# A change to a kernel

A Trainium2 kernel in raw Bass. Each change is traced through the code before it is run; then its result is given, and at the end why.

## The inputs

From the reference program:

~~~python
D_MODEL = 1024
BATCH = 1
SEQ = 128
DEPTH = 2
DEC_BATCH = 1
DEC_SEQ = 512
PAST_LEN = 128
GRID_W = 64
HEAD_DIM = 64
N_DIR = 2
ATT_WIDTH = 3 * D_MODEL // 8
ATT_HEADS = ATT_WIDTH // HEAD_DIM
ATT_KV_HEADS = 2
ATT_GROUP = ATT_HEADS // ATT_KV_HEADS
KV_WIDTH = ATT_KV_HEADS * HEAD_DIM
WINDOW = 128
ATT_BLOCK = 128
ATT_SCALE = HEAD_DIM ** -0.5
ROPE_BASE = 10000.0
SSD_WIDTH = 3 * D_MODEL // 8
SSD_HEADS = SSD_WIDTH // HEAD_DIM
SSD_STATE = 64
SSD_GROUPS = 2
SSD_CONV = 5
SSD_CHUNK = 128
SSD_CONV_CH = SSD_WIDTH + 2 * SSD_GROUPS * SSD_STATE
RWKV_WIDTH = D_MODEL // 4
RWKV_HEADS = RWKV_WIDTH // HEAD_DIM
RWKV_W_RANK = 64
RWKV_A_RANK = 64
RWKV_G_RANK = 128
RWKV_COLS = 3 * RWKV_WIDTH + RWKV_W_RANK + RWKV_A_RANK + RWKV_G_RANK
RWKV_GN_EPS = 64e-5
RWKV_SPLITS = (RWKV_WIDTH, 2 * RWKV_WIDTH, 3 * RWKV_WIDTH, 3 * RWKV_WIDTH + RWKV_W_RANK, 3 * RWKV_WIDTH + RWKV_W_RANK + RWKV_A_RANK)
IN_COLS = sum(IN_SIZES)
DEEPNORM_ALPHA = (2 * DEPTH) ** 0.25
~~~

The reference program's inputs, by name, type and shape:

~~~text
x_prompt: float32 [1, 128, 1024]
x_sample: float32 [1, 512, 1024]
cache_k: float32 [1, 2, 128, 2, 64]
cache_v: float32 [1, 2, 128, 2, 64]
state_ssd: float32 [1, 2, 2, 6, 64, 64]
state_rwkv: float32 [1, 2, 2, 4, 64, 64]
c: float32 [1, 1024]
c_ctx: float32 [1024]
w_mod: float32 [2, 1024, 6144]
b_mod: float32 [2, 6144]
w_in: float32 [2, 1024, 2700]
w_out: float32 [2, 1024, 1024]
attn_sink: float32 [2, 6]
ssd_conv_w: float32 [2, 5, 640]
ssd_conv_b: float32 [2, 640]
ssd_dt_bias: float32 [2, 2, 6]
ssd_a_log: float32 [2, 2, 6]
ssd_d: float32 [2, 6]
ssd_norm_w: float32 [2, 384]
rwkv_mu: float32 [2, 1024]
rwkv_w0: float32 [2, 2, 256]
rwkv_w_up: float32 [2, 2, 64, 256]
rwkv_a0: float32 [2, 2, 256]
rwkv_a_up: float32 [2, 2, 64, 256]
rwkv_g_up: float32 [2, 128, 256]
rwkv_k_k: float32 [2, 256]
rwkv_k_a: float32 [2, 256]
rwkv_r_k: float32 [2, 4, 64]
rwkv_gn_w: float32 [2, 256]
rwkv_gn_b: float32 [2, 256]
ln1_w: float32 [2, 1024]
ln1_b: float32 [2, 1024]
ln2_w: float32 [2, 1024]
ln2_b: float32 [2, 1024]
ffn_w_in: float32 [2, 1024, 5632]
ffn_w_out: float32 [2, 2816, 1024]
~~~

## The kernel

This version passes the check below. Parts that the changes do not touch are left out, as marked.

~~~python
from contextlib import ExitStack
import numpy as np
import concourse.bass as bass
import concourse.mybir as mybir
ALU = mybir.AluOpType
ACT = mybir.ActivationFunctionType
F32 = mybir.dt.float32
AX = mybir.AxisListType
P = 128
D = 1024
KT = D // P
DEPTH = 2
CTX = 128
LAT = 512
TOK = CTX + LAT
NCH = TOK // P
GRID_W = 64
HD = 64
ROPE_BASE = 10000.0
ATT_H = 6
ATT_T = 3
SSD_H = 6
RW_H = 4
CONV = 5
FFN_T = 22
ALPHA = (2 * DEPTH) ** 0.25
LN_EPS = 1e-5
GN_EPS = 64e-5
SCALE = HD ** -0.5
NEG_BIG = -1e30
DECAY = float(np.exp(np.float32(-0.5)))
TQ, TK_, TV, TZ, TX, TB, TC, TR, TKK, TVV, TWA, TG = 0, 3, 4, 5, 8, 11, 12, 13, 15, 17, 19, 20
N_IN = 21
PW = TOK + 6
CTX0, LAT0 = 2, CTX + 4
SLOT = 8 * 256
RING = 4
MOD_T = 48
MOD_SLOTS = 24
MOD_FIRST = 8
IN_SLOTS, OUT_SLOTS, UP_SLOTS, DOWN_PAIRS, DOWN_PARTS = 11, 4, FFN_T, 4, 3
MOD_AFTER_IN = [2, 2, 2, 2, 2, 1, 1, 1, 1, 1, 1]
assert sum(MOD_AFTER_IN) == MOD_SLOTS - MOD_FIRST
VEC = {}
# ... lines 45 to 50 left out
NVEC = _n
CON = {}
# ... lines 53 to 58 left out
NCON = _n
NROW = ATT_H + 4 * SSD_H
N_SMALL = 7
def stream_order():
    order = [("mod", 0, i) for i in range(MOD_FIRST)]
    for l in range(DEPTH):
        m = MOD_FIRST
        for i in range(IN_SLOTS):
            order.append(("in", l, i))
            for _ in range(MOD_AFTER_IN[i]):
                order.append(("mod", l, m))
                m += 1
        order += [("out", l, i) for i in range(OUT_SLOTS)]
        for i in range(UP_SLOTS):
            order.append(("up", l, i))
            if l + 1 < DEPTH and i % 2 == 0 and i // 2 < MOD_FIRST:
                order.append(("mod", l + 1, i // 2))
        order += [("down", l, i) for i in range(DOWN_PAIRS * DOWN_PARTS)]
    return order
SCR_SIZE = 12200
def place(*sizes):
    at, out = 0, {}
    for name, size in sizes:
        out[name] = at
        at += size
    assert at <= SCR_SIZE, at
    return out
SA_ = place(("vt", 640), ("e", 2048), ("et", 2048), ("osb", 384), ("rot", 1024), ("nm", 30), ("mx", 30),
            ("sum", 30), ("es", 30), ("den", 30), ("nms", 30))
SS_ = place(("xb", 2560), ("cs0", 384), ("cs", 1536), ("sp", 1920), ("ea", 768), ("g", 1536), ("cbm", 512),
            ("xd", 768), ("t1", 768), ("y", 384), ("small", 900))
SR_ = place(("ar", 2560), ("gb", 2048), ("gk", 2048), ("m", 1024), ("mt", 1024), ("x", 1024),
            ("tok", 1024), ("s", 256), ("s0", 256), ("small", 160))
ST_ = place(("ar", 2560), ("sw", 2560), ("sa", 2560), ("kk", 1280), ("l", 640), ("t1", 640), ("t2", 640),
            ("kd", 1280))
class Track:
    def __init__(self, eng, own):
        self.eng, self.own_sem, self.count, self.last = eng, own, {}, None
    def sig(self, ins, sem):
        ins.then_inc(sem, 1)
        self.count[id(sem)] = self.count.get(id(sem), 0) + 1
        self.last = (sem, self.count[id(sem)])
    def own(self, ins):
        self.sig(ins, self.own_sem)
    def hold(self):
        self.eng.wait_ge(*self.last)
def build(nc, stream, xin, consts, conds, bmods, vecs, rows, kctx, vctx, lora, gup, ssd0, rwkv0,
          y_out, k_out, v_out, ssd_out, rwkv_out):
    ctx = ExitStack()
    with ctx:
        def sb(name, shape):
            return ctx.enter_context(nc.sbuf_tensor(name, shape, F32))
        def sem(name):
            return ctx.enter_context(nc.semaphore(name))
        xt = sb("xt", [P, KT, TOK])
        h = sb("h", [P, KT, TOK])
        mix = h
        proj = sb("proj", [P, N_IN + 1, PW])
        ring = sb("ring", [P, RING, KT, 256])
        con = sb("con", [P, NCON])
        vc = sb("vc", [P, NVEC])
        bm = sb("bm", [P, DEPTH, MOD_T])
        row = sb("row", [P, NROW + ATT_H])
# ... lines 122 to 124 left out
        gu = sb("gu", [P, 256])
        mod = sb("mod", [P, MOD_T, 2])
        cond = sb("cond", [P, KT, 2])
        dtr = sb("dtr", [P, NCH, 12])
        t2 = sb("t2", [P, 2, TOK])
        rstd = sb("rstd", [P, TOK])
        mus = sb("mus", [P, 24])
        dec = sb("dec", [P, 2, 4, NCH])
        init_rw = sb("init_rw", [P, 256])
        fin_rw = sb("fin_rw", [P, 256])
        scr = sb("scr", [P, SCR_SIZE])
        ps = ctx.enter_context(nc.psum_tensor("ps", [P, 8, 512], F32))
        psf = ps[:].rearrange("p b n -> p (b n)")
        pflat = proj[:].rearrange("p t n -> p (t n)")
        def C(name, n=P, j=0):
            a = CON[name] + j * n
            return con[:, a:a + n]
        def V(name, j=0, n=1):
            return vc[:, VEC[name] + j:VEC[name] + j + n]
        def pair(i):
            return psf[:, 1024 * i + 384:1024 * i + 1024]
        def bank(i, n=512, a=0):
            return ps[:, i, a:a + n]
        def S(where, name, n, a=0):
            a = where[name] + a
            return scr[:, a:a + n]
        def T(t):
            return proj[:, t, 0:TOK]
        def ch(t, c):
            return proj[:, t, P * c:P * c + P]
# ... lines 155 to 157 left out
        s_slot = [sem(f"s_slot{i}") for i in range(RING)]
# ... lines 159 to 165 left out
        s_bar = sem("s_bar")
        s_dense = sem("s_dense")
        s_free = [sem("s_free_a"), sem("s_free_a2"), sem("s_free_v")]
        s_cond = sem("s_cond")
        s_modps = sem("s_modps")
        s_mod = sem("s_mod")
        s_h = sem("s_h")
        s_res = sem("s_res")
# ... lines 174 to 272 left out
        order = stream_order()
        NS = len(order)
        D_IN, D_OUT, D_UP, D_DOWN = 0, 22, 30, 74
        N_DENSE = 82
        N_BAR = 6
        def barrier(eng, tr, n):
            tr.hold()
            eng.sem_inc(s_bar, 1)
            eng.wait_ge(s_bar, 4 * (n + 1))
        def freed(n):
            l, i = divmod(n, N_DENSE)
            if n % 2 == 0:
                return s_free[0], n // 2 + 1
            if D_UP <= i < D_DOWN:
                return s_free[2], l * FFN_T + (i - D_UP) // 2 + 1
            return s_free[1], (N_DENSE // 2 - FFN_T) * l + (i // 2 if i < D_UP else i // 2 - FFN_T) + 1
        def wait_pair_free(eng, n):
            if n >= 2:
                eng.wait_ge(*freed(n - 2))
        def padded(i):
            return TX <= i < N_IN
        RW_UNITS = [(d, hp) for d in range(2) for hp in range(2)]
        def op_blocks(which, d, hp):
# ... lines 296 to 301 left out
        VTOK = pflat[:, TKK * PW:TKK * PW + 1280].rearrange("p (c n) -> p c n", c=NCH)
        OTOK = pflat[:, TR * PW:TR * PW + 1280].rearrange("p (c n) -> p c n", c=NCH)
        def s0(d, hp):
            return S(SR_, "s0", HD, HD * (2 * d + hp))
        def lv_(d):
            return t2[:, d, 0:512]
        def xs(which, n, a):
            return S(SR_, "x", n, 512 * which + a)
# ... lines 310 to 313 left out
        def inv_count(l, i, d, j, turned):
            base = 22 * (NCH * l + i)
            return base + (20 + d + 1 if j == 6 else 4 * (j - 1) + 2 * d + turned + 1)
        used_by, tiles, mods, parts = [], 0, 0, 0
        for kind, l, i in order:
            if kind == "mod":
                mods += 1
                used_by.append((s_modps, mods))
            elif kind == "down":
                used_by.append((s_dense, N_DENSE * l + D_DOWN + 2 * (i // DOWN_PARTS) + 2))
            else:
                first = {"in": D_IN, "out": D_OUT, "up": D_UP}[kind]
                used_by.append((s_dense, N_DENSE * l + first + 2 * i + 2))
        block = ctx.enter_context(nc.Block())
        @block.sync
        def _(sp):
# ... lines 330 to 345 left out
        def _(pe):
            tr = Track(pe, s_pe)
            mm = nc.tensor.matmul
            slot = [0]
            nbar = [0]
            def bar():
                barrier(pe, tr, nbar[0])
                nbar[0] += 1
            def take():
                n = slot[0]
                slot[0] += 1
                pe.wait_ge(s_slot[n % RING], 16 * (n // RING + 1))
                return ring[:, n % RING]
            def tp(out, in_):
                return nc.tensor.transpose(out, in_, C("ident"))
            def mod_slot(l, i):
                w = take()
                if i == 0:
                    if l:
                        pe.wait_ge(s_mod, 2 * l)
                for j in range(2):
                    for k in range(KT):
                        a = 2 * (2 * i + j)
                        ins = mm(bank(4, 2, a), w[:, k, P * j:P * j + P], cond[:, k, :],
                                 start=(k == 0), stop=(k == KT - 1))
                tr.sig(ins, s_modps)
            def dense(n, parts, rhs, first=None, used=()):
                wait_pair_free(pe, n)
                acc = pair(n % 2)
                ks = [(w, col, k, kk) for w, col, k0, kn in parts for k, kk in
                      ((k0 + q, q) for q in range(kn))]
                for i, (w, col, k, kk) in enumerate(ks):
                    if first is not None:
                        pe.wait_ge(s_h, first + k + 1)
                    for a, b in ((CTX, TOK), (0, CTX)):
                        ins = mm(acc[:, a:b], w[:, kk, col:col + P], rhs(k)[:, a:b],
                                 start=(i == 0), stop=(i == len(ks) - 1))
                tr.sig(ins, s_dense)
            pe.wait_ge(s_const, 48)
            pe.wait_ge(s_cond, 1)
            for i in range(MOD_FIRST):
                mod_slot(0, i)
            def norm(n):
                for k in range(KT):
                    pe.wait_ge(s_res, KT * n + k + 1)
                    for a, b in ((CTX, TOK), (0, CTX)):
                        ins = mm(pair(2)[:, a:b], C("ones"), xt[:, k, a:b], start=(k == 0),
                                 stop=(k == KT - 1))
                tr.sig(ins, s_mu)
                for k in range(KT):
                    pe.wait_ge(s_sq, KT * n + k + 1)
                    for a, b in ((CTX, TOK), (0, CTX)):
                        ins = mm(pair(3)[:, a:b], C("ones"), t2[:, k % 2, a:b], start=(k == 0),
                                 stop=(k == KT - 1))
                    tr.sig(ins, s_var)
# ... lines 401 to 700 left out
            for l in range(DEPTH):
                base = N_DENSE * l
                m = MOD_FIRST
                for i in range(IN_SLOTS):
                    w = take()
                    for j in range(2):
                        t = 2 * i + j
                        if t < N_IN:
                            dense(base + t, [(w, P * j, 0, KT)], lambda k: h[:, k, :],
                                  first=(2 * l * KT if t == 0 else None))
                        else:
                            wait_pair_free(pe, base + t)
                            for c in range(NCH):
                                for k in range(KT):
                                    ins = mm(psf[:, 1024 + 12 * c:1024 + 12 * c + 12],
                                             h[:, k, P * c:P * c + P], w[:, k, P:P + 12],
                                             start=(k == 0), stop=(k == KT - 1))
                            tr.sig(ins, s_dense)
                    for _ in range(MOD_AFTER_IN[i]):
                        mod_slot(l, m)
# ... lines 721 to 728 left out
                rwkv_scan(l)
                bar()
                for i in range(OUT_SLOTS):
                    w = take()
                    for j in range(2):
                        dense(base + D_OUT + 2 * i + j, [(w, P * j, 0, KT)], lambda k: mix[:, k, :])
                norm(2 * l)
                for i in range(UP_SLOTS):
                    w = take()
                    for j in range(2):
                        dense(base + D_UP + 2 * i + j, [(w, P * j, 0, KT)], lambda k: h[:, k, :],
                              first=((2 * l + 1) * KT if i == 0 and j == 0 else None))
                    if l + 1 < DEPTH and i % 2 == 0 and i // 2 < MOD_FIRST:
                        mod_slot(l + 1, i // 2)
                pe.wait_ge(s_free[2], FFN_T * (l + 1))
                for i in range(DOWN_PAIRS):
                    ws = [take() for _ in range(DOWN_PARTS)]
                    for j in range(2):
                        parts = [(w, P * j, 8 * q, min(8, FFN_T - 8 * q)) for q, w in enumerate(ws)]
                        dense(base + D_DOWN + 2 * i + j, parts, lambda k: T(k))
                norm(2 * l + 1)
                bar()
        @block.scalar
        def _(act):
            tr = Track(act, s_act)
            nbar = [0]
            def bar():
                barrier(act, tr, nbar[0])
                nbar[0] += 1
            def A(out, in_, f, bias=0.0, scale=1.0, **kw):
                return nc.scalar.activation(out, in_, f, bias=bias, scale=scale, **kw)
            def evict(n, out):
                act.wait_ge(s_dense, n + 1)
                acc = pair(n % 2)
                if out is None:
                    return acc
                i = n % N_DENSE
                if padded(i):
                    tr.own(nc.scalar.copy(proj[:, i, CTX0:CTX0 + CTX], acc[:, 0:CTX]))
                    ins = nc.scalar.copy(proj[:, i, LAT0:LAT0 + LAT], acc[:, CTX:TOK])
                else:
                    ins = nc.scalar.copy(out, acc)
                tr.sig(ins, s_free[n % 2])
            def modulate(group, k, which):
                sh, sc = (0, 8) if which == 0 else (24, 32)
                for c, (a, b) in enumerate(((CTX, TOK), (0, CTX))):
                    cc = 1 - c
                    ins = A(h[:, k, a:b], xt[:, k, a:b], ACT.Identity, bias=mod[:, sh + k, cc:cc + 1],
                            scale=mod[:, sc + k, cc:cc + 1])
                    if c == 0:
                        tr.own(ins)
                tr.sig(ins, s_h)
            def gated(n, k, gate, group):
                act.wait_ge(s_dense, n + 1)
                g = KT * group + k
                if g >= 2:
                    act.wait_ge(s_res, g - 1)
                if k < 2 and group:
                    act.wait_ge(s_var, KT * group)
                acc = pair(n % 2)
                tr.own(A(t2[:, k % 2, CTX:TOK], acc[:, CTX:TOK], ACT.Copy, scale=mod[:, gate + k, 1:2]))
                tr.sig(A(t2[:, k % 2, 0:CTX], acc[:, 0:CTX], ACT.Copy, scale=mod[:, gate + k, 0:1]),
                       s_free[n % 2])
            def norm(group, modulate_next):
                for k in range(KT):
                    act.wait_ge(s_cen, KT * group + k + 1)
                    if k >= 2:
                        act.wait_ge(s_var, KT * group + k - 1)
                    tr.sig(A(t2[:, k % 2], xt[:, k], ACT.Square), s_sq)
                act.wait_ge(s_var, KT * group + KT)
                tr.sig(A(rstd[:], pair(3), ACT.Sqrt, bias=C("eps", 1)), s_std)
                if modulate_next is not None:
                    for k in range(KT):
                        act.wait_ge(s_ln, KT * group + k + 1)
                        modulate(group, k, modulate_next)
            act.wait_ge(s_const, 48)
            tr.sig(A(cond[:], cond[:], ACT.Silu), s_cond)
            act.wait_ge(s_x, 16)
            act.wait_ge(s_mod, 1)
            for k in range(KT):
                modulate(0, k, 0)
            def attention(l):
                act.wait_ge(a_v, l + 1)
                tr.sig(nc.scalar.copy(S(SA_, "vt", 640), psf[:, 0:640]), a_vt)
# ... lines 813 to 888 left out
            def rwkv_features(l):
# ... lines 890 to 908 left out
                for u, (hp, d) in enumerate((hp, d) for hp in range(2) for d in range(2)):
                    i = 2 * d + hp
                    act.wait_ge(r_cum, 4 * l + u + 1)
                    lcol = S(ST_, "l", TOK).rearrange("p (c n) -> p c n", c=NCH)
                    t1 = S(ST_, "t1", TOK).rearrange("p (c n) -> p c n", c=NCH)
                    tt2 = S(ST_, "t2", TOK).rearrange("p (c n) -> p c n", c=NCH)
                    end = P - 1 if d == 0 else 0
                    tr.own(A(dec[:, 0, i], lcol[:, :, HD], ACT.Exp, scale=-DECAY))
                    tr.own(A(dec[:, 1, i], t1[:, :, end], ACT.Exp, scale=-DECAY))
# ... lines 918 to 938 left out
                tr.sig(A(sm, sm, ACT.Sqrt, bias=C("eps", 1, 2), scale=1.0 / HD), r_ostd)
            for l in range(DEPTH):
                base = N_DENSE * l
                for t in range(N_IN):
                    evict(base + t, T(t))
                n = base + N_IN
                act.wait_ge(s_dense, n + 1)
                tr.sig(nc.scalar.copy(dtr[:].rearrange("p c n -> p (c n)"), psf[:, 1024:1084]), s_free[1])
                bar()
                attention(l)
# ... lines 949 to 955 left out
                bar()
                act.wait_ge(s_mod, 2 * l + 2)
                for k in range(KT):
                    gated(base + D_OUT + k, k, 16, 2 * l)
                norm(2 * l, 1)
                for i in range(FFN_T):
                    n = base + D_UP + 2 * i
                    act.wait_ge(s_dense, n + 1)
                    tr.sig(A(T(i), pair(0), ACT.Silu), s_free[0])
                for k in range(KT):
                    gated(base + D_DOWN + k, k, 40, 2 * l + 1)
                if l + 1 < DEPTH:
                    act.wait_ge(s_mod, 2 * (l + 1) + 1)
                norm(2 * l + 1, 0 if l + 1 < DEPTH else None)
                bar()
        @block.vector
        def _(dve):
# ... lines 973 to 975 left out
            def bar():
                barrier(dve, tr, nbar[0])
                nbar[0] += 1
            def own(ins):
                tr.own(ins)
                tr.hold()
            def modulation(l, a, b):
                first = a == 0
                dve.wait_ge(s_modps, MOD_SLOTS * l + (MOD_FIRST if first else MOD_SLOTS))
                own(v.tensor_tensor(mod[:, a:b, :], bank(4, 2 * (b - a), 2 * a).rearrange("p (t c) -> p t c", c=2),
                                    bm[:, l, a:b].unsqueeze(2).broadcast_to([P, b - a, 2]), ALU.add))
                s = (8, 16) if first else (32, 40)
                tr.sig(v.tensor_scalar(mod[:, s[0]:s[1], :], mod[:, s[0]:s[1], :], 1.0, None, ALU.add), s_mod)
            def norm(group, first, w, b):
                for k in range(KT):
                    dve.wait_ge(*freed(first + k))
                    tr.sig(v.scalar_tensor_tensor(xt[:, k], xt[:, k], ALPHA, t2[:, k % 2], ALU.mult, ALU.add),
                           s_res)
                dve.wait_ge(s_mu, group + 1)
                for k in range(KT):
                    tr.sig(v.tensor_tensor(xt[:, k], xt[:, k], pair(2), ALU.subtract), s_cen)
                dve.wait_ge(s_std, group + 1)
                own(v.reciprocal(rstd[:], rstd[:]))
                for k in range(KT):
                    own(v.tensor_tensor(xt[:, k], xt[:, k], rstd[:], ALU.mult))
                    tr.sig(v.tensor_scalar(xt[:, k], xt[:, k], V(w, k), V(b, k), ALU.mult, ALU.add), s_ln)
            def attention(l):
                for t in range(4):
                    x = proj[:, TQ + t, CTX:TOK]
                    rot = S(SA_, "rot", LAT, LAT * (t % 2))
# ... lines 1006 to 1063 left out
                def X(a, n=60):
                    return scr[:, sm + a:sm + a + n]
# ... lines 1066 to 1148 left out
                        own(v.tensor_tensor(y, S(SS_, "t1", 384), S(SS_, "t1", 384, 384), ALU.add))
# ... lines 1150 to 1167 left out
            def rwkv_features(l):
# ... lines 1169 to 1177 left out
                        ins = v.scalar_tensor_tensor(T(TR + t)[:, o:o + n], S(ST_, "sw", n, a + f),
                                                     mus[:, 8 + t:9 + t], S(ST_, "kk", n, a + f),
                                                     ALU.mult, ALU.add)
# ... lines 1181 to 1186 left out
                    own(v.tensor_scalar(kk[:, hp], T(TKK + hp), V("kk", hp), None, ALU.mult))
# ... lines 1188 to 1192 left out
                for u, (hp, d) in enumerate((hp, d) for hp in range(2) for d in range(2)):
                    i = 2 * d + hp
                    dve.wait_ge(r_sig, 8 * l + 8)
                    if u:
                        dve.wait_ge(r_exp, 4 * l + u)
                    L, t1, tt2 = (S(ST_, n, TOK) for n in ("l", "t1", "t2"))
                    sw = S(ST_, "sw", TOK, TOK * i)
                    if d == 0:
                        own(v.tensor_tensor_scan(L, C("reset", TOK), sw, 0.0, ALU.mult, ALU.add))
# ... lines 1202 to 1214 left out
                    own(v.tensor_tensor(be, ka, c5(S(ST_, "sa", TOK, TOK * i)), ALU.mult))
# ... lines 1216 to 1307 left out
                    own(v.tensor_tensor(mix[:, 6 + hp], mix[:, 6 + hp], y, ALU.mult))
            dve.wait_ge(s_const, 48)
            modulation(0, 0, 16)
            for l in range(DEPTH):
                modulation(l, 16, MOD_T)
                bar()
                dve.wait_ge(s_small, 16 * N_SMALL * (l + 1))
                attention(l)
# ... lines 1316 to 1319 left out
                bar()
                rwkv_scan(l)
                bar()
                norm(2 * l, N_DENSE * l + D_OUT, "ln1w", "ln1b")
                for i in range(FFN_T):
                    n = N_DENSE * l + D_UP + 2 * i
                    dve.wait_ge(s_dense, n + 2)
                    dve.wait_ge(s_free[0], n // 2 + 1)
                    tr.sig(v.tensor_tensor(T(i), T(i), pair(1), ALU.mult), s_free[2])
                if l + 1 < DEPTH:
                    modulation(l + 1, 0, 16)
                norm(2 * l + 1, N_DENSE * l + D_DOWN, "ln2w", "ln2b")
                bar()
        @block.gpsimd
        def _(pool):
# ... lines 1335 to 1337 left out
            def bar():
                barrier(pool, tr, nbar[0])
                nbar[0] += 1
            def own(ins):
                tr.own(ins)
                tr.hold()
# ... lines 1344 to 1385 left out
                    ins = g_.tensor_tensor(S(SS_, "xd", 384, 384 * d).rearrange("p (h n) -> p h n", h=6),
                                           S(SS_, "xb", 384, 512 * c).rearrange("p (h n) -> p h n", h=6),
                                           scr[:, a:a + 6].unsqueeze(2).broadcast_to([P, 6, HD]), ALU.mult)
# ... lines 1389 to 1395 left out
                    tr.sig(g_.tensor_tensor(S(ST_, "sw", 642, 642 * (t % 2)), proj[:, TR + t, 1:643],
                                            proj[:, TR + t, 3:645], ALU.add), r_sum)
# ... lines 1398 to 1408 left out
                    tr.sig(g_.tensor_tensor(sa, sa, S(ST_, "kk", TOK, TOK * hp), ALU.mult), r_kd)
# ... lines 1410 to 1452 left out
    def put(name, m, j=0):
        c[:, CON[name] + j * m.shape[1]:CON[name] + (j + 1) * m.shape[1]] = m
    i = np.arange(P)
    row, col = i[:, None], i[None, :]
# ... lines 1457 to 1488 left out
def kernel(**inputs):
# ... lines 1490 to 1492 left out
    L = DEPTH
    def cat(parts, axis):
        return np.concatenate(parts, axis=axis)
# ... lines 1496 to 1501 left out
    def columns(a):
        return a.reshape(-1, P).T
# ... lines 1504 to 1517 left out
    order = stream_order()
# ... lines 1519 to 1544 left out
    args = [nc.dram_tensor(k, v.shape, F32, kind="ExternalInput").ap() for k, v in arrays.items()]
    args += [nc.dram_tensor(k, s, F32, kind="ExternalOutput").ap() for k, s in outs.items()]
# ... lines 1547 to 1555 left out
~~~

## The check

Each version is built for the chip and then run in the instruction-level simulator with its race detector on. The run must end, and the outputs must be finite and agree with the reference within bounds. A version can fail by a data race, a semaphore race, a deadlock, NaN or inf, wrong values, a read of memory that it has not written, or a refusal by the build. The simulator fills memory that was never written with NaN and refuses most reads of bytes that still belong to an earlier tile. The race detector takes semaphore waits and drains, with what follows from them, as order. Queue order serves between TensorE's matmuls and transposes, except in the row-tile case below; on another engine it does not order a compute instruction's write after an earlier compute instruction's read, whatever the distance. It also counts as data races, when nothing orders them, two engines on one PSUM bank and 32-partition quadrant, reads included; two matmuls from different row tiles of one tiling mode into one bank and quadrant; and two Pool instructions in which different Q7 cores both read or both write the same 16 partitions, the cores being counted from each operand's start partition. A wait on an engine's compute instruction covers its earlier compute instructions. Most reads of SBUF or PSUM bytes last written under another tensor's name are refused, padding included.

## Change 1, to the kernel above

~~~diff
--- before.py
+++ after.py
@@ -5,6 +5,7 @@
 ALU = mybir.AluOpType
 ACT = mybir.ActivationFunctionType
 F32 = mybir.dt.float32
+F32R = mybir.dt.float32r
 AX = mybir.AxisListType
 P = 128
 D = 1024
@@ -34,7 +35,7 @@
 PW = TOK + 6
 CTX0, LAT0 = 2, CTX + 4
 SLOT = 8 * 256
-RING = 4
+RING = 2
 MOD_T = 48
 MOD_SLOTS = 24
 MOD_FIRST = 8
@@ -59,23 +60,34 @@
 NCON = _n
 NROW = ATT_H + 4 * SSD_H
 N_SMALL = 7
-def stream_order():
-    order = [("mod", 0, i) for i in range(MOD_FIRST)]
+def use_order():
+    use = [("mod", 0, i) for i in range(MOD_FIRST)]
     for l in range(DEPTH):
         m = MOD_FIRST
         for i in range(IN_SLOTS):
-            order.append(("in", l, i))
+            use.append(("in", l, i))
             for _ in range(MOD_AFTER_IN[i]):
-                order.append(("mod", l, m))
+                use.append(("mod", l, m))
                 m += 1
-        order += [("out", l, i) for i in range(OUT_SLOTS)]
+        use += [("out", l, i) for i in range(OUT_SLOTS)]
         for i in range(UP_SLOTS):
-            order.append(("up", l, i))
+            use.append(("up", l, i))
             if l + 1 < DEPTH and i % 2 == 0 and i // 2 < MOD_FIRST:
-                order.append(("mod", l + 1, i // 2))
-        order += [("down", l, i) for i in range(DOWN_PAIRS * DOWN_PARTS)]
+                use.append(("mod", l + 1, i // 2))
+        use += [("down", l, i) for i in range(DOWN_PAIRS * DOWN_PARTS)]
+    return use
+def stream_order():
+    use = use_order()
+    dense = [u for u in use if u[0] != "mod"]
+    order, seen = [], 0
+    for u in use:
+        if u[0] == "mod":
+            order.append(u)
+        else:
+            order += dense[:2] if seen == 0 else dense[seen + 1:seen + 2]
+            seen += 1
     return order
-SCR_SIZE = 12200
+SCR_SIZE = 11776
 def place(*sizes):
     at, out = 0, {}
     for name, size in sizes:
@@ -86,11 +98,14 @@
 SA_ = place(("vt", 640), ("e", 2048), ("et", 2048), ("osb", 384), ("rot", 1024), ("nm", 30), ("mx", 30),
             ("sum", 30), ("es", 30), ("den", 30), ("nms", 30))
 SS_ = place(("xb", 2560), ("cs0", 384), ("cs", 1536), ("sp", 1920), ("ea", 768), ("g", 1536), ("cbm", 512),
-            ("xd", 768), ("t1", 768), ("y", 384), ("small", 900))
+            ("xd", 768), ("t1", 768), ("y", 384), ("small", 640))
 SR_ = place(("ar", 2560), ("gb", 2048), ("gk", 2048), ("m", 1024), ("mt", 1024), ("x", 1024),
             ("tok", 1024), ("s", 256), ("s0", 256), ("small", 160))
-ST_ = place(("ar", 2560), ("sw", 2560), ("sa", 2560), ("kk", 1280), ("l", 640), ("t1", 640), ("t2", 640),
+ST_ = place(("ar", 2560), ("sw", 2560), ("sa", 2560), ("kk", 1280), ("l", 640), ("t1", 640),
             ("kd", 1280))
+ARENA = max(2 * KT * TOK, SCR_SIZE) + 4 * SLOT
+def nc_offset(nc, tensor):
+    return nc.sbuf_base - 4 * ARENA
 class Track:
     def __init__(self, eng, own):
         self.eng, self.own_sem, self.count, self.last = eng, own, {}, None
@@ -110,11 +125,20 @@
             return ctx.enter_context(nc.sbuf_tensor(name, shape, F32))
         def sem(name):
             return ctx.enter_context(nc.semaphore(name))
+        def at(name, shape, offset, dtype=F32):
+            return nc.alloc_sbuf_tensor_at(name, shape, dtype, offset=offset)
         xt = sb("xt", [P, KT, TOK])
-        h = sb("h", [P, KT, TOK])
-        mix = h
         proj = sb("proj", [P, N_IN + 1, PW])
         ring = sb("ring", [P, RING, KT, 256])
+        arena = ctx.enter_context(nc.sbuf_tensor("arena", [P, ARENA], F32))
+        base = nc_offset(nc, arena)
+        xh = at("xh", [P, KT, TOK], base, F32R)
+        xl = at("xl", [P, KT, TOK], base + 4 * KT * TOK, F32R)
+        scr = at("scr", [P, SCR_SIZE], base)
+        wbase = base + 4 * max(2 * KT * TOK, SCR_SIZE)
+        wh = at("wh", [P, 2, KT, 256], wbase, F32R)
+        wl = at("wl", [P, 2, KT, 256], wbase + 8 * SLOT, F32R)
+        mix = at("mix", [P, KT, TOK], wbase)
         con = sb("con", [P, NCON])
         vc = sb("vc", [P, NVEC])
         bm = sb("bm", [P, DEPTH, MOD_T])
@@ -125,6 +149,7 @@
         gu = sb("gu", [P, 256])
         mod = sb("mod", [P, MOD_T, 2])
         cond = sb("cond", [P, KT, 2])
+        rawh = sb("rawh", [P, 2, TOK])
         dtr = sb("dtr", [P, NCH, 12])
         t2 = sb("t2", [P, 2, TOK])
         rstd = sb("rstd", [P, TOK])
@@ -132,7 +157,6 @@
         dec = sb("dec", [P, 2, 4, NCH])
         init_rw = sb("init_rw", [P, 256])
         fin_rw = sb("fin_rw", [P, 256])
-        scr = sb("scr", [P, SCR_SIZE])
         ps = ctx.enter_context(nc.psum_tensor("ps", [P, 8, 512], F32))
         psf = ps[:].rearrange("p b n -> p (b n)")
         pflat = proj[:].rearrange("p t n -> p (t n)")
@@ -166,6 +190,12 @@
         s_bar = sem("s_bar")
         s_dense = sem("s_dense")
         s_free = [sem("s_free_a"), sem("s_free_a2"), sem("s_free_v")]
+        s_whigh = sem("s_whigh")
+        s_wlow = sem("s_wlow")
+        s_hhigh = sem("s_hhigh")
+        s_hid_high = sem("s_hid_high")
+        s_hid = sem("s_hid")
+        s_hid_used = sem("s_hid_used")
         s_cond = sem("s_cond")
         s_modps = sem("s_modps")
         s_mod = sem("s_mod")
@@ -279,6 +309,9 @@
             tr.hold()
             eng.sem_inc(s_bar, 1)
             eng.wait_ge(s_bar, 4 * (n + 1))
+        def done(n):
+            l, i = divmod(n, N_DENSE)
+            return D_DOWN * l + i + 1
         def freed(n):
             l, i = divmod(n, N_DENSE)
             if n % 2 == 0:
@@ -287,8 +320,18 @@
                 return s_free[2], l * FFN_T + (i - D_UP) // 2 + 1
             return s_free[1], (N_DENSE // 2 - FFN_T) * l + (i // 2 if i < D_UP else i // 2 - FFN_T) + 1
         def wait_pair_free(eng, n):
-            if n >= 2:
+            l, i = divmod(n, N_DENSE)
+            if D_DOWN <= i < D_DOWN + 4:
+                if i >= D_DOWN + 2:
+                    eng.wait_ge(*freed(n - 4))
+            elif D_DOWN + 4 <= i:
+                eng.wait_ge(*freed(n - 4))
+            elif n >= 2:
                 eng.wait_ge(*freed(n - 2))
+        def down_pair(i):
+            return 2 if i % 2 == 0 else 0
+        def hid_at(i, k):
+            return (FFN_T * i + k) % KT
         def padded(i):
             return TX <= i < N_IN
         RW_UNITS = [(d, hp) for d in range(2) for hp in range(2)]
@@ -314,16 +357,28 @@
         def inv_count(l, i, d, j, turned):
             base = 22 * (NCH * l + i)
             return base + (20 + d + 1 if j == 6 else 4 * (j - 1) + 2 * d + turned + 1)
-        used_by, tiles, mods, parts = [], 0, 0, 0
-        for kind, l, i in order:
+        used_by, mods, dense_slots = [], 0, 0
+        split_slots = []
+        for n, (kind, l, i) in enumerate(order):
             if kind == "mod":
                 mods += 1
                 used_by.append((s_modps, mods))
-            elif kind == "down":
-                used_by.append((s_dense, N_DENSE * l + D_DOWN + 2 * (i // DOWN_PARTS) + 2))
             else:
-                first = {"in": D_IN, "out": D_OUT, "up": D_UP}[kind]
-                used_by.append((s_dense, N_DENSE * l + first + 2 * i + 2))
+                dense_slots += 1
+                used_by.append((s_wlow, dense_slots))
+                split_slots.append((n, kind, l, i))
+        PER_DENSE = IN_SLOTS + OUT_SLOTS + UP_SLOTS + DOWN_PAIRS * DOWN_PARTS
+        def slot_read(q):
+            n, kind, l, i = split_slots[q]
+            if kind == "down":
+                mp, part = divmod(i, DOWN_PARTS)
+                return s_hid_used, (DOWN_PAIRS * l + mp) * FFN_T + min(KT * part + KT, FFN_T)
+            first = {"in": D_IN, "out": D_OUT, "up": D_UP}[kind]
+            return s_dense, D_DOWN * l + first + 2 * i + 2
+        split_after = {KT - 3: 1, 2 * KT - 3: 2, FFN_T - 1: 3}
+        def mod_to_h(e):
+            g, k = divmod(e, KT)
+            return KT * (g + (g + 1) // 2) + k + 1
         block = ctx.enter_context(nc.Block())
         @block.sync
         def _(sp):
@@ -346,20 +401,18 @@
         def _(pe):
             tr = Track(pe, s_pe)
             mm = nc.tensor.matmul
-            slot = [0]
             nbar = [0]
             def bar():
                 barrier(pe, tr, nbar[0])
                 nbar[0] += 1
-            def take():
-                n = slot[0]
-                slot[0] += 1
+            def take(l, i):
+                n = order.index(("mod", l, i))
                 pe.wait_ge(s_slot[n % RING], 16 * (n // RING + 1))
                 return ring[:, n % RING]
             def tp(out, in_):
                 return nc.tensor.transpose(out, in_, C("ident"))
             def mod_slot(l, i):
-                w = take()
+                w = take(l, i)
                 if i == 0:
                     if l:
                         pe.wait_ge(s_mod, 2 * l)
@@ -369,23 +422,33 @@
                         ins = mm(bank(4, 2, a), w[:, k, P * j:P * j + P], cond[:, k, :],
                                  start=(k == 0), stop=(k == KT - 1))
                 tr.sig(ins, s_modps)
-            def dense(n, parts, rhs, first=None, used=()):
+            dense_slot = [0]
+            def take_split():
+                q = dense_slot[0]
+                dense_slot[0] += 1
+                pe.wait_ge(s_wlow, q + 1)
+                return q % 2
+            def terms(out, a_hi, a_lo, b_hi, b_lo, first, last):
+                mm(out, a_hi, b_hi, start=first, stop=False)
+                mm(out, a_lo, b_hi, start=False, stop=False)
+                return mm(out, a_hi, b_lo, start=False, stop=last)
+            def dense(n, w, col, first=None):
                 wait_pair_free(pe, n)
                 acc = pair(n % 2)
-                ks = [(w, col, k, kk) for w, col, k0, kn in parts for k, kk in
-                      ((k0 + q, q) for q in range(kn))]
-                for i, (w, col, k, kk) in enumerate(ks):
+                for k in range(KT):
                     if first is not None:
                         pe.wait_ge(s_h, first + k + 1)
                     for a, b in ((CTX, TOK), (0, CTX)):
-                        ins = mm(acc[:, a:b], w[:, kk, col:col + P], rhs(k)[:, a:b],
-                                 start=(i == 0), stop=(i == len(ks) - 1))
+                        ins = terms(acc[:, a:b], wh[:, w, k, col:col + P], wl[:, w, k, col:col + P],
+                                    xh[:, k, a:b], xl[:, k, a:b], k == 0, k == KT - 1)
                 tr.sig(ins, s_dense)
             pe.wait_ge(s_const, 48)
             pe.wait_ge(s_cond, 1)
             for i in range(MOD_FIRST):
                 mod_slot(0, i)
-            def norm(n):
+            def norm(n, last):
+                pe.wait_ge(*freed(last))
+                pe.wait_ge(*freed(last - 1))
                 for k in range(KT):
                     pe.wait_ge(s_res, KT * n + k + 1)
                     for a, b in ((CTX, TOK), (0, CTX)):
@@ -702,19 +765,19 @@
                 base = N_DENSE * l
                 m = MOD_FIRST
                 for i in range(IN_SLOTS):
-                    w = take()
+                    w = take_split()
                     for j in range(2):
                         t = 2 * i + j
                         if t < N_IN:
-                            dense(base + t, [(w, P * j, 0, KT)], lambda k: h[:, k, :],
-                                  first=(2 * l * KT if t == 0 else None))
+                            dense(base + t, w, P * j, first=(3 * l * KT if t == 0 else None))
                         else:
                             wait_pair_free(pe, base + t)
                             for c in range(NCH):
                                 for k in range(KT):
-                                    ins = mm(psf[:, 1024 + 12 * c:1024 + 12 * c + 12],
-                                             h[:, k, P * c:P * c + P], w[:, k, P:P + 12],
-                                             start=(k == 0), stop=(k == KT - 1))
+                                    ins = terms(psf[:, 1024 + 12 * c:1024 + 12 * c + 12],
+                                                xh[:, k, P * c:P * c + P], xl[:, k, P * c:P * c + P],
+                                                wh[:, w, k, P:P + 12], wl[:, w, k, P:P + 12],
+                                                k == 0, k == KT - 1)
                             tr.sig(ins, s_dense)
                     for _ in range(MOD_AFTER_IN[i]):
                         mod_slot(l, m)
@@ -729,24 +792,35 @@
                 rwkv_scan(l)
                 bar()
                 for i in range(OUT_SLOTS):
-                    w = take()
+                    w = take_split()
                     for j in range(2):
-                        dense(base + D_OUT + 2 * i + j, [(w, P * j, 0, KT)], lambda k: mix[:, k, :])
-                norm(2 * l)
+                        dense(base + D_OUT + 2 * i + j, w, P * j,
+                              first=((3 * l + 1) * KT if i == 0 and j == 0 else None))
+                norm(2 * l, base + D_UP - 1)
                 for i in range(UP_SLOTS):
-                    w = take()
+                    w = take_split()
                     for j in range(2):
-                        dense(base + D_UP + 2 * i + j, [(w, P * j, 0, KT)], lambda k: h[:, k, :],
-                              first=((2 * l + 1) * KT if i == 0 and j == 0 else None))
+                        dense(base + D_UP + 2 * i + j, w, P * j,
+                              first=((3 * l + 2) * KT if i == 0 and j == 0 else None))
                     if l + 1 < DEPTH and i % 2 == 0 and i // 2 < MOD_FIRST:
                         mod_slot(l + 1, i // 2)
-                pe.wait_ge(s_free[2], FFN_T * (l + 1))
                 for i in range(DOWN_PAIRS):
-                    ws = [take() for _ in range(DOWN_PARTS)]
+                    accs = [pair(down_pair(i) + j) for j in range(2)]
                     for j in range(2):
-                        parts = [(w, P * j, 8 * q, min(8, FFN_T - 8 * q)) for q, w in enumerate(ws)]
-                        dense(base + D_DOWN + 2 * i + j, parts, lambda k: T(k))
-                norm(2 * l + 1)
+                        wait_pair_free(pe, base + D_DOWN + 2 * i + j)
+                    for k in range(FFN_T):
+                        if k % KT == 0:
+                            w = take_split()
+                        e = (DOWN_PAIRS * l + i) * FFN_T + k
+                        pe.wait_ge(s_hid, e + 1)
+                        for j in range(2):
+                            col = P * j
+                            for a, b in ((CTX, TOK), (0, CTX)):
+                                ins = terms(accs[j][:, a:b], wh[:, w, k % KT, col:col + P],
+                                            wl[:, w, k % KT, col:col + P], xh[:, hid_at(i, k), a:b],
+                                            xl[:, hid_at(i, k), a:b], k == 0, k == FFN_T - 1)
+                        tr.sig(ins, s_hid_used)
+                norm(2 * l + 1, base + D_DOWN + 5)
                 bar()
         @block.scalar
         def _(act):
@@ -757,8 +831,16 @@
                 nbar[0] += 1
             def A(out, in_, f, bias=0.0, scale=1.0, **kw):
                 return nc.scalar.activation(out, in_, f, bias=bias, scale=scale, **kw)
+            def split_high(q):
+                if q >= len(split_slots):
+                    return
+                n = split_slots[q][0]
+                act.wait_ge(s_slot[n % RING], 16 * (n // RING + 1))
+                if q >= 2:
+                    act.wait_ge(*slot_read(q - 2))
+                tr.sig(nc.scalar.copy(wh[:, q % 2], ring[:, n % RING]), s_whigh)
             def evict(n, out):
-                act.wait_ge(s_dense, n + 1)
+                act.wait_ge(s_dense, done(n))
                 acc = pair(n % 2)
                 if out is None:
                     return acc
@@ -769,23 +851,28 @@
                 else:
                     ins = nc.scalar.copy(out, acc)
                 tr.sig(ins, s_free[n % 2])
-            def modulate(group, k, which):
+            def modulate(k, which, e):
                 sh, sc = (0, 8) if which == 0 else (24, 32)
-                for c, (a, b) in enumerate(((CTX, TOK), (0, CTX))):
-                    cc = 1 - c
-                    ins = A(h[:, k, a:b], xt[:, k, a:b], ACT.Identity, bias=mod[:, sh + k, cc:cc + 1],
-                            scale=mod[:, sc + k, cc:cc + 1])
-                    if c == 0:
+                if e >= 2:
+                    act.wait_ge(s_h, mod_to_h(e - 2))
+                for c, (a, b) in ((1, (CTX, TOK)), (0, (0, CTX))):
+                    ins = A(rawh[:, k % 2, a:b], xt[:, k, a:b], ACT.Identity, bias=mod[:, sh + k, c:c + 1],
+                            scale=mod[:, sc + k, c:c + 1])
+                    if c:
                         tr.own(ins)
-                tr.sig(ins, s_h)
-            def gated(n, k, gate, group):
-                act.wait_ge(s_dense, n + 1)
+                tr.own(ins)
+                tr.hold()
+                tr.sig(nc.scalar.copy(xh[:, k], rawh[:, k % 2]), s_hhigh)
+            def gated(n, k, gate, group, pr=None):
+                if pr is None:
+                    act.wait_ge(s_dense, done(n))
+                    pr = n % 2
                 g = KT * group + k
                 if g >= 2:
                     act.wait_ge(s_res, g - 1)
                 if k < 2 and group:
                     act.wait_ge(s_var, KT * group)
-                acc = pair(n % 2)
+                acc = pair(pr)
                 tr.own(A(t2[:, k % 2, CTX:TOK], acc[:, CTX:TOK], ACT.Copy, scale=mod[:, gate + k, 1:2]))
                 tr.sig(A(t2[:, k % 2, 0:CTX], acc[:, 0:CTX], ACT.Copy, scale=mod[:, gate + k, 0:1]),
                        s_free[n % 2])
@@ -800,13 +887,15 @@
                 if modulate_next is not None:
                     for k in range(KT):
                         act.wait_ge(s_ln, KT * group + k + 1)
-                        modulate(group, k, modulate_next)
+                        modulate(k, modulate_next, KT * (group + 1) + k)
             act.wait_ge(s_const, 48)
             tr.sig(A(cond[:], cond[:], ACT.Silu), s_cond)
             act.wait_ge(s_x, 16)
             act.wait_ge(s_mod, 1)
             for k in range(KT):
-                modulate(0, k, 0)
+                modulate(k, 0, k)
+            split_high(0)
+            split_high(1)
             def attention(l):
                 act.wait_ge(a_v, l + 1)
                 tr.sig(nc.scalar.copy(S(SA_, "vt", 640), psf[:, 0:640]), a_vt)
@@ -911,7 +1000,7 @@
                     act.wait_ge(r_cum, 4 * l + u + 1)
                     lcol = S(ST_, "l", TOK).rearrange("p (c n) -> p c n", c=NCH)
                     t1 = S(ST_, "t1", TOK).rearrange("p (c n) -> p c n", c=NCH)
-                    tt2 = S(ST_, "t2", TOK).rearrange("p (c n) -> p c n", c=NCH)
+                    tt2 = rawh[:, 0].rearrange("p (c n) -> p c n", c=NCH)
                     end = P - 1 if d == 0 else 0
                     tr.own(A(dec[:, 0, i], lcol[:, :, HD], ACT.Exp, scale=-DECAY))
                     tr.own(A(dec[:, 1, i], t1[:, :, end], ACT.Exp, scale=-DECAY))
@@ -939,10 +1028,13 @@
                 tr.sig(A(sm, sm, ACT.Sqrt, bias=C("eps", 1, 2), scale=1.0 / HD), r_ostd)
             for l in range(DEPTH):
                 base = N_DENSE * l
+                q0 = PER_DENSE * l
                 for t in range(N_IN):
                     evict(base + t, T(t))
+                    if t % 2 == 1 and t // 2 + 2 < IN_SLOTS:
+                        split_high(q0 + t // 2 + 2)
                 n = base + N_IN
-                act.wait_ge(s_dense, n + 1)
+                act.wait_ge(s_dense, done(n))
                 tr.sig(nc.scalar.copy(dtr[:].rearrange("p c n -> p (c n)"), psf[:, 1024:1084]), s_free[1])
                 bar()
                 attention(l)
@@ -956,14 +1048,45 @@
                 bar()
                 act.wait_ge(s_mod, 2 * l + 2)
                 for k in range(KT):
+                    tr.sig(nc.scalar.copy(xh[:, k], mix[:, k]), s_hhigh)
+                act.wait_ge(s_h, (3 * l + 2) * KT)
+                q0 += IN_SLOTS
+                split_high(q0)
+                split_high(q0 + 1)
+                for k in range(KT):
                     gated(base + D_OUT + k, k, 16, 2 * l)
+                    if k % 2 == 1:
+                        split_high(q0 + 2 + k // 2)
                 norm(2 * l, 1)
+                q0 += OUT_SLOTS
                 for i in range(FFN_T):
                     n = base + D_UP + 2 * i
-                    act.wait_ge(s_dense, n + 1)
+                    act.wait_ge(s_dense, done(n))
                     tr.sig(A(T(i), pair(0), ACT.Silu), s_free[0])
-                for k in range(KT):
-                    gated(base + D_DOWN + k, k, 40, 2 * l + 1)
+                    split_high(q0 + 2 + i)
+                q0 += UP_SLOTS
+                for i in range(DOWN_PAIRS):
+                    for k in range(FFN_T):
+                        e = (DOWN_PAIRS * l + i) * FFN_T + k
+                        if i == 0 and k < KT:
+                            act.wait_ge(s_dense, done(base + D_DOWN - 1))
+                        else:
+                            act.wait_ge(s_hid_used, e - KT + 1)
+                        if i == 0:
+                            act.wait_ge(s_free[2], FFN_T * l + k + 1)
+                        tr.sig(nc.scalar.copy(xh[:, hid_at(i, k)], T(k)), s_hid_high)
+                        if i and k == KT:
+                            for j in range(2):
+                                gated(base + D_DOWN + 2 * i - 2 + j, 2 * i - 2 + j, 40, 2 * l + 1,
+                                      down_pair(i - 1) + j)
+                        if k in split_after and (i or split_after[k] > 1):
+                            split_high(q0 + DOWN_PARTS * i + split_after[k])
+                q0 += DOWN_PAIRS * DOWN_PARTS
+                if l + 1 < DEPTH:
+                    split_high(q0 + 1)
+                act.wait_ge(s_hid_used, DOWN_PAIRS * FFN_T * (l + 1))
+                for j in range(2):
+                    gated(base + D_DOWN + 6 + j, 6 + j, 40, 2 * l + 1, down_pair(DOWN_PAIRS - 1) + j)
                 if l + 1 < DEPTH:
                     act.wait_ge(s_mod, 2 * (l + 1) + 1)
                 norm(2 * l + 1, 0 if l + 1 < DEPTH else None)
@@ -986,11 +1109,19 @@
                                     bm[:, l, a:b].unsqueeze(2).broadcast_to([P, b - a, 2]), ALU.add))
                 s = (8, 16) if first else (32, 40)
                 tr.sig(v.tensor_scalar(mod[:, s[0]:s[1], :], mod[:, s[0]:s[1], :], 1.0, None, ALU.add), s_mod)
-            def norm(group, first, w, b):
-                for k in range(KT):
-                    dve.wait_ge(*freed(first + k))
-                    tr.sig(v.scalar_tensor_tensor(xt[:, k], xt[:, k], ALPHA, t2[:, k % 2], ALU.mult, ALU.add),
-                           s_res)
+            def split_low(q):
+                if q >= len(split_slots):
+                    return
+                n = split_slots[q][0]
+                dve.wait_ge(s_whigh, q + 1)
+                tr.sig(v.tensor_tensor(wl[:, q % 2], ring[:, n % RING], wh[:, q % 2], ALU.subtract), s_wlow)
+            def input_low(k, e, src):
+                dve.wait_ge(s_hhigh, e + 1)
+                tr.sig(v.tensor_tensor(xl[:, k], src, xh[:, k], ALU.subtract), s_h)
+            def residual(group, first, k):
+                dve.wait_ge(*freed(first + k))
+                tr.sig(v.scalar_tensor_tensor(xt[:, k], xt[:, k], ALPHA, t2[:, k % 2], ALU.mult, ALU.add), s_res)
+            def norm(group, w, b, h_event):
                 dve.wait_ge(s_mu, group + 1)
                 for k in range(KT):
                     tr.sig(v.tensor_tensor(xt[:, k], xt[:, k], pair(2), ALU.subtract), s_cen)
@@ -999,6 +1130,10 @@
                 for k in range(KT):
                     own(v.tensor_tensor(xt[:, k], xt[:, k], rstd[:], ALU.mult))
                     tr.sig(v.tensor_scalar(xt[:, k], xt[:, k], V(w, k), V(b, k), ALU.mult, ALU.add), s_ln)
+                    if h_event is not None and k:
+                        input_low(k - 1, h_event + k - 1, rawh[:, (k - 1) % 2])
+                if h_event is not None:
+                    input_low(KT - 1, h_event + KT - 1, rawh[:, (KT - 1) % 2])
             def attention(l):
                 for t in range(4):
                     x = proj[:, TQ + t, CTX:TOK]
@@ -1195,7 +1330,7 @@
                     dve.wait_ge(r_sig, 8 * l + 8)
                     if u:
                         dve.wait_ge(r_exp, 4 * l + u)
-                    L, t1, tt2 = (S(ST_, n, TOK) for n in ("l", "t1", "t2"))
+                    L, t1, tt2 = S(ST_, "l", TOK), S(ST_, "t1", TOK), rawh[:, 0]
                     sw = S(ST_, "sw", TOK, TOK * i)
                     if d == 0:
                         own(v.tensor_tensor_scan(L, C("reset", TOK), sw, 0.0, ALU.mult, ALU.add))
@@ -1308,7 +1443,14 @@
                     own(v.tensor_tensor(mix[:, 6 + hp], mix[:, 6 + hp], y, ALU.mult))
             dve.wait_ge(s_const, 48)
             modulation(0, 0, 16)
+            for k in range(KT):
+                input_low(k, k, rawh[:, k % 2])
+            split_low(0)
+            split_low(1)
             for l in range(DEPTH):
+                q0 = PER_DENSE * l
+                for i in range(2, IN_SLOTS):
+                    split_low(q0 + i)
                 modulation(l, 16, MOD_T)
                 bar()
                 dve.wait_ge(s_small, 16 * N_SMALL * (l + 1))
@@ -1320,15 +1462,43 @@
                 bar()
                 rwkv_scan(l)
                 bar()
-                norm(2 * l, N_DENSE * l + D_OUT, "ln1w", "ln1b")
+                for k in range(KT):
+                    input_low(k, (3 * l + 1) * KT + k, mix[:, k])
+                q0 += IN_SLOTS
+                split_low(q0)
+                split_low(q0 + 1)
+                for k in range(KT):
+                    residual(2 * l, N_DENSE * l + D_OUT, k)
+                    if k % 2 == 1:
+                        split_low(q0 + 2 + k // 2)
+                norm(2 * l, "ln1w", "ln1b", (3 * l + 2) * KT)
+                q0 += OUT_SLOTS
                 for i in range(FFN_T):
                     n = N_DENSE * l + D_UP + 2 * i
-                    dve.wait_ge(s_dense, n + 2)
+                    dve.wait_ge(s_dense, done(n + 1))
                     dve.wait_ge(s_free[0], n // 2 + 1)
                     tr.sig(v.tensor_tensor(T(i), T(i), pair(1), ALU.mult), s_free[2])
+                    split_low(q0 + 2 + i)
                 if l + 1 < DEPTH:
                     modulation(l + 1, 0, 16)
-                norm(2 * l + 1, N_DENSE * l + D_DOWN, "ln2w", "ln2b")
+                q0 += UP_SLOTS
+                for i in range(DOWN_PAIRS):
+                    for k in range(FFN_T):
+                        e = (DOWN_PAIRS * l + i) * FFN_T + k
+                        dve.wait_ge(s_hid_high, e + 1)
+                        tr.sig(v.tensor_tensor(xl[:, hid_at(i, k)], T(k), xh[:, hid_at(i, k)], ALU.subtract),
+                               s_hid)
+                        if i and k == KT:
+                            residual(2 * l + 1, N_DENSE * l + D_DOWN, 2 * i - 2)
+                            residual(2 * l + 1, N_DENSE * l + D_DOWN, 2 * i - 1)
+                        if k in split_after and (i or split_after[k] > 1):
+                            split_low(q0 + DOWN_PARTS * i + split_after[k])
+                q0 += DOWN_PAIRS * DOWN_PARTS
+                if l + 1 < DEPTH:
+                    split_low(q0 + 1)
+                residual(2 * l + 1, N_DENSE * l + D_DOWN, 6)
+                residual(2 * l + 1, N_DENSE * l + D_DOWN, 7)
+                norm(2 * l + 1, "ln2w", "ln2b", (3 * l + 3) * KT if l + 1 < DEPTH else None)
                 bar()
         @block.gpsimd
         def _(pool):
~~~

### Trace

1. Hunks in order.
- F32R; RING 4→2; `use_order` with dense slots streamed one ahead; SCR_SIZE 11776; SS_ small 640; ST_ loses t2.
- Arena holding xh/xl (aliasing scr) and wh/wl (aliasing mix); rawh added; h removed.
- New semaphores s_whigh, s_wlow, s_hhigh, s_hid_high, s_hid, s_hid_used.
- `done`, `freed`/`wait_pair_free`, `down_pair`, `hid_at`, `used_by`, `slot_read`, `mod_to_h`.
- PE: three-term products, down interleaved over two pairs, norm waits.
- ACT: `split_high`, two-stage `modulate`, out and down copies, gated moved into the down loop.
- DVE: `split_low`, `input_low`, `residual`, new norm; tt2 becomes rawh[:, 0].

2. Does it fit? Bytes per partition before: xt 20480 + h 20480 + proj 56848 + ring 32768 + scr 48800 = 179376. After: xt 20480 + proj 56848 + ring 16384 + arena 4·(11776+8192) = 79872 + rawh 5120 = 178704. That is 672 less. SS_ sums to 11136+640 = 11776, SR_ to 11424, ST_ to 11520, so `place` accepts them. wh takes 16384 bytes at wbase and wl 16384 after it, exactly 4·4·SLOT. mix takes 20480 bytes from wbase and ends inside wl. Whether SS_ small ever reached past 640 is in left-out lines.

3. Stream against ring of 2. Order: mods n=0..7, in0 n=8, in1 n=9, mod8 n=10, mod9 n=11, in2 n=12, mod10 n=13, mod11 n=14, in3. n=10 needs s_wlow 1 and n=11 s_wlow 2, both given by the initial splits. n=12 needs mod8, which PE runs after in0. mod11 (n=14) needs s_wlow 3, from `split_high(2)` after evict t=1, which needs s_dense 2 only. No cycle. Tail: in10, mod22, out0, mod23, out1. mod23 needs mod22; out1 needs out0's low split, first wanted after the scans. The sync block is left out; whether it ties other waits to stream positions cannot be read.

4. Up phase. Stream is up i+1, mod, up i+2, up i+3. mod's ring predecessor is up i, up i+2's is up i+1 (split at iteration i-1), up i+3's is the mod. `split_high(up i+2)` waits for both tiles of up i; the second needs only DVE's multiply i-1, ahead of DVE's next split. It moves.

5. Down splits. Up iterations 20, 21 give down parts 0, 1. `split_after` gives i=0: 2, 3; i=1: 4, 5, 6; i=2: 7, 8, 9; i=3: 10, 11, 12. Part 12 is layer 1's in0; then `split_high(q0 + 1)` gives in1. In layer 1, q=98 equals len and returns. At i=3, k=13, q=11 waits for part 9 read, s_hid_used 66+8; PE's eight products need copies k=0..7, already issued. PE at i=1 k=0 needs part 3, split at i=0 k=21 after count 16. Is the low half overwritten early? DVE waits s_whigh, and ACT's copy waited on `slot_read(q - 2)`; ordered through ACT. Parity q%2 stays right with 49 per layer.

6. The eight-slot hidden ring. Copy e waits s_hid_used e-7, meaning entry e-8 consumed. e=8 (i=0) waits 1; e=22 waits 15; e=87 waits 80. For k<8 at i=0 ACT waits s_dense for all up tiles, so xh is no longer read. i=0 also waits s_free[2] 22l+k+1 for the multiply; later i reuse T(k). 88 is a multiple of 8, so layer 1 starts at slot 0 again.

7. PSUM. Pair 0: banks 0, 1; pair 1: 2, 3; pair 2: 4 (columns 384 on), 5; pair 3: 6, 7. Does down i=0 in bank 4 meet DVE's `modulation(l+1, 0, 16)`? The first product waits s_hid 88l+1, which DVE issues after that held instruction, so they are ordered. Tiles 2, 3 wait `freed(n - 4)`, the last up pair; tiles 4, 5 wait for tiles 0, 1; tiles 6, 7 for 2, 3. norm waits for tiles 4, 5: `freed(79)` gives s_free[1] 18, and in 11 + out 4 + down 3 = 18. Tiles 6, 7 lie in pairs 0, 1, away from norm's pairs. The first-product flag clears a whole bank's written bits (the Trainium skill, PSUM); the groups interleaved here lie in separate banks, and the twelve-column groups run one after another.

8. Gated at i, k=8 waits 22i+1 used, so the previous pair's sums are complete. s_res for g=2i-1 needs residuals through 2i-3, done at the previous i. DVE's residuals wait on the freed counts from ACT. The last two wait 88(l+1). No circle.

9. Event numbers. s_h per layer: 24l modulated, 24l+8 mix, 24l+16 norm. `mod_to_h`: g=1 gives 16+k+1, g=2 gives 24, g=3 gives 40; these match. ACT modulate k waits on low k-2, which DVE issues after ln k-1; low k-1 waits for high k-1. It advances. rawh reuse is ordered by s_h, and ACT holds between writing rawh and copying it.

10. Aliases. Can wh be written over mix while read? `act.wait_ge(s_h, (3 * l + 2) * KT)` follows all eight low halves; each waited for ACT's own copy, so both engines' reads of mix are complete, ACT's own included. DVE's wl write over mix comes after s_whigh, hence after the same wait. scr gives way to xh only after a barrier whose `tr.hold()` covers earlier work, and in-phase PE reads end before the next barrier through the last mod signal. Each alias is written under its own name before being read on the printed lines. DMAs touching scr, if any, are unseen.

11. Operands. Both operands of each changed product are float32r, written by ACT copy or DVE subtract; the ALU is fp32. hi·hi, lo·hi, hi·lo leave only lo·lo out. Whole-slot splits of part 2 read columns PE never uses. DVE's subtract inputs both start at partition 0.

12. Weighing. No printed line yields a cycle, an unordered pair or a bad count. The riskiest new access is wh over mix, closed by the s_h wait at (3l+2)·8. The remaining risk is in unseen sync code and small-buffer offsets. The forecast is that it should pass.

Verdict before the run: it passes the check (chance of passing: 75 in 100).

### Result

The version passed the check.

## Why change 1 passed

A near version deadlocked:

~~~text
DeadlockException: Deadlock detected!
simulate(): machine quiescent with 53 timeline(s) still parked — deadlock:
  core 0 I-16437: parked on SemWait { wait: SyncWait { sync_type: semaphore, id: 113, ant_name: Some("s_dense"), wait_mode: sem_ge_imm, wait_value: Some(83), wait_reg: None }, receive_overhead_ns: 8 }
  core 0 I-18938: parked on SemWait { wait: SyncWait { sync_type: semaphore, id: 117, ant_name: Some("s_whigh"), wait_mode: sem_ge_imm, wait_value: Some(52), wait_reg: None }, receive_overhead_ns: 7 }
[cut]
~~~

From that version to this one:

~~~diff
--- before.py
+++ after.py
@@ -310,4 +310,7 @@
             eng.sem_inc(s_bar, 1)
             eng.wait_ge(s_bar, 4 * (n + 1))
+        def done(n):
+            l, i = divmod(n, N_DENSE)
+            return D_DOWN * l + i + 1
         def freed(n):
             l, i = divmod(n, N_DENSE)
@@ -372,5 +375,5 @@
                 return s_hid_used, (DOWN_PAIRS * l + mp) * FFN_T + min(KT * part + KT, FFN_T)
             first = {"in": D_IN, "out": D_OUT, "up": D_UP}[kind]
-            return s_dense, N_DENSE * l + first + 2 * i + 2
+            return s_dense, D_DOWN * l + first + 2 * i + 2
         split_after = {KT - 3: 1, 2 * KT - 3: 2, FFN_T - 1: 3}
         def mod_to_h(e):
@@ -838,5 +841,5 @@
                 tr.sig(nc.scalar.copy(wh[:, q % 2], ring[:, n % RING]), s_whigh)
             def evict(n, out):
-                act.wait_ge(s_dense, n + 1)
+                act.wait_ge(s_dense, done(n))
                 acc = pair(n % 2)
                 if out is None:
@@ -863,5 +866,5 @@
             def gated(n, k, gate, group, pr=None):
                 if pr is None:
-                    act.wait_ge(s_dense, n + 1)
+                    act.wait_ge(s_dense, done(n))
                     pr = n % 2
                 g = KT * group + k
@@ -1032,5 +1035,5 @@
                         split_high(q0 + t // 2 + 2)
                 n = base + N_IN
-                act.wait_ge(s_dense, n + 1)
+                act.wait_ge(s_dense, done(n))
                 tr.sig(nc.scalar.copy(dtr[:].rearrange("p c n -> p (c n)"), psf[:, 1024:1084]), s_free[1])
                 bar()
@@ -1059,5 +1062,5 @@
                 for i in range(FFN_T):
                     n = base + D_UP + 2 * i
-                    act.wait_ge(s_dense, n + 1)
+                    act.wait_ge(s_dense, done(n))
                     tr.sig(A(T(i), pair(0), ACT.Silu), s_free[0])
                     split_high(q0 + 2 + i)
@@ -1067,5 +1070,5 @@
                         e = (DOWN_PAIRS * l + i) * FFN_T + k
                         if i == 0 and k < KT:
-                            act.wait_ge(s_dense, base + D_DOWN)
+                            act.wait_ge(s_dense, done(base + D_DOWN - 1))
                         else:
                             act.wait_ge(s_hid_used, e - KT + 1)
@@ -1473,5 +1476,5 @@
                 for i in range(FFN_T):
                     n = N_DENSE * l + D_UP + 2 * i
-                    dve.wait_ge(s_dense, n + 2)
+                    dve.wait_ge(s_dense, done(n + 1))
                     dve.wait_ge(s_free[0], n // 2 + 1)
                     tr.sig(v.tensor_tensor(T(i), T(i), pair(1), ALU.mult), s_free[2])
~~~

The easiest break was the meaning of `s_dense` once the down products stopped raising it. They signal `tr.sig(ins, s_hid_used)`, so a layer raises `s_dense` by 22 + 8 + 44 = 74, while tile numbers still step by `N_DENSE` = 82. `done(n)` returns `D_DOWN * l + i + 1`, and `slot_read` uses `D_DOWN * l`. For n = 82 the wait is 75, exactly what PE's first layer-1 tile gives.

The near version waited for n + 1 = 83. Layer 0 was unaffected, because there both formulas agree. In layer 1, PE can finish tiles 82 and 83, reaching 76. Tile 84 then waits for `freed(82)`, `s_free[0]` at 42, which only ACT's `evict(82)` gives. ACT stands in that evict waiting for 83.

The message fits: I-16437 is parked on `s_dense` 83. I-18938 on `s_whigh` 52 is likely DVE's `split_low(51)`, q = 49 + 2, whose `split_high(51)` stands behind the stuck evictions. The message prints no engine. The changed `slot_read` would have asked 84 instead of 76 for q - 2 = 49.

The deciding rule comes from the code: a wait value must be one that the increments reach without first needing what the waiter does next. PE would raise `s_dense` to 83 only with its ninth layer-1 tile, and its third already needs ACT's eviction.

On a chip. No chip run of this version is shown, and a pass in the simulator leaves that open.

The trace in hindsight. The forecast was right. No single step decided it; step 12 summed up steps that found no cycle. The recounts hold: 178704 bytes, 49 slots per layer, `s_free[1]` 18, `s_h` 16.

A gap remains: step 1 lists `done`, but no later step counts layer 1's `s_dense`, 74 raised against 82 tiles, the very place where the near version hung. Step 12's "bad count" claim thus lacked that check, though it is true.

Steps 2, 3, 10 and 11 touched left-out lines: small offsets, the sync stream, DMAs into scr, and the ring bytes of part 2's unused columns. The pass settles the stream and offset doubts for the simulator.

To carry over. When a change moves some products to another semaphore, recount what the old one reaches per layer, and test the second layer's first wait in every consumer that derives its value from the tile number.
